# A change to a kernel

A Trainium2 kernel in Tile. Each change is traced through the code before it is run; then its result is given, and at the end why.

## The inputs

From the reference program:

~~~python
D_MODEL = 1024
BATCH = 1
SEQ = 256
DEPTH = 2
GRID_W = 64
CTX_LEN = 256
ATT_HEADS = 8
ATT_HEAD_DIM = 64
ATT_QK_DIM = ATT_HEADS * 2 * ATT_HEAD_DIM
ATT_V_DIM = ATT_HEADS * 2 * ATT_HEAD_DIM
Q_BLOCK = 128
ROPE_BASE = 10000.0
ROPE_PAIRS = ATT_HEAD_DIM // 4
SSD_D_INNER = 2 * D_MODEL
SSD_HEAD_DIM = 64
SSD_HEADS = SSD_D_INNER // SSD_HEAD_DIM
SSD_GROUPS = 8
SSD_STATE = 128
SSD_CONV = 5
SSD_CHUNK = 128
SSD_CONV_DIM = SSD_D_INNER + 2 * SSD_GROUPS * SSD_STATE
D_FF = 4 * D_MODEL
N_BRANCH = 2
N_MOD = 6
IN_DIM = 2 * ATT_QK_DIM + ATT_V_DIM + SSD_D_INNER + SSD_CONV_DIM + 2 * SSD_HEADS + N_BRANCH * D_MODEL
kernel_name = 'hybrid_diffattn_ssd_dit_trunk'
~~~

The reference program's inputs, by name, type and shape:

~~~text
x: float32 [1, 256, 1024]
c: float32 [1, 1024]
ctx: float32 [1, 256, 1024]
c_ctx: float32 [1024]
ada_w: float32 [2, 1024, 6144]
ada_b: float32 [2, 6144]
norm_mix_g: float32 [2, 1024]
w_in: float32 [2, 1024, 11328]
conv_w: float32 [2, 5, 4096]
conv_b: float32 [2, 4096]
dt_bias_f: float32 [2, 32]
dt_bias_b: float32 [2, 32]
a_log_f: float32 [2, 32]
a_log_b: float32 [2, 32]
ssd_d: float32 [2, 32]
ssd_norm_g: float32 [2, 2048]
lambda_q1: float32 [2, 64]
lambda_k1: float32 [2, 64]
lambda_q2: float32 [2, 64]
lambda_k2: float32 [2, 64]
attn_subln_g: float32 [2, 128]
w_attn_o: float32 [2, 1024, 1024]
w_ssd_o: float32 [2, 2048, 1024]
w_out: float32 [2, 1024, 1024]
norm_mlp_g: float32 [2, 1024]
w_mlp1: float32 [2, 1024, 4096]
w_mlp2: float32 [2, 4096, 1024]
final_norm_g: float32 [1024]
~~~

## The kernel

This version passes the check below. Parts that the changes do not touch are left out, as marked.

~~~python
import math
from contextlib import ExitStack
import numpy as np
import concourse.bass as bass
import concourse.tile as tile
from concourse import mybir
from concourse._compat import with_exitstack
F32 = mybir.dt.float32
F32R = mybir.dt.float32r
BF16 = mybir.dt.bfloat16
I32 = mybir.dt.int32
AF = mybir.ActivationFunctionType
ALU = mybir.AluOpType
AX = mybir.AxisListType
PSUM = bass.MemoryType.PSUM
DRAM = bass.MemoryType.DRAM
P = 128
D = 1024
KD = D // P
SEQ = 256
TOK = 512
NT = 4
DEPTH = 2
G = 8
HPG = 4
HD = 64
KF = 4
NV = 8 + 8 + 16 + 160 + 32 + 16 + 1 + 48
VB = 272
@with_exitstack
def trunk(ctx, tc, x_in, c_in, ada_w, wt, wb, pv, rows, consts, fin_g, out):
    nc = tc.nc
    V, A, PE, GP = nc.vector, nc.scalar, nc.tensor, nc.gpsimd
    pool = lambda name, bufs=1, **kw: ctx.enter_context(tc.tile_pool(name=name, bufs=bufs, **kw))
    cp = pool("cp")
    wp = pool("wp")
    hp = pool("hp")
# ... lines 38 to 49 stand in the diff
    def S_tile(i, n=TOK):
        return sp.tile([P, n], F32, tag=f"S{i}", name=f"S{i}")
    def raw_tile(src, n):
        raw = wp.tile([P, n], F32, tag="raw", name="raw", bufs=4)
        nc.sync.dma_start(raw, src)
        return raw
    def load_w(src, n=D, eng=None):
        raw = raw_tile(src, n)
        hi = wp.tile([P, n], F32R, tag="whi", name="whi", bufs=3)
        A.copy(hi, raw)
        lo = wp.tile([P, n], F32R, tag="wlo", name="wlo", bufs=2)
        (eng or GP).tensor_sub(lo, raw, hi.bitcast(F32))
        return hi, lo
    def mm3(ps, w, xs, n, first=True, last=True):
        hi, lo = w
        nk = len(xs)
        for k, (xh, xl) in enumerate(xs):
            ks = slice(k * P, (k + 1) * P)
            PE.matmul(ps, lhsT=hi[:, ks], rhs=xh[:, :n], start=first and k == 0, stop=False)
            PE.matmul(ps, lhsT=hi[:, ks], rhs=xl[:, :n], start=False, stop=False)
            PE.matmul(ps, lhsT=lo[:, ks], rhs=xh[:, :n], start=False, stop=last and k == nk - 1)
    def rsqrt_small(pl, y, x, shp):
        t = pl.tile(shp, F32, tag="nwt", name="nwt", bufs=2)
        V.tensor_scalar(t.bitcast(I32), x.bitcast(I32), 1, None, op0=ALU.logical_shift_right)
        V.tensor_scalar(y.bitcast(I32), t.bitcast(I32), -1.0, float(0x5F3759DF), op0=ALU.mult, op1=ALU.add)
        V.tensor_scalar(x, x, -0.5, None, op0=ALU.mult)
        for _ in range(3):
# ... lines 77 to 117 stand in the diff
    def make_h(pl, xs, rb, aff, bof, T):
        hs = []
        for k in range(KD):
            t = pl.tile([P, T], F32, tag="ht", name="ht", bufs=3)
            V.tensor_mul(t, xs[k][:, :T], rb)
            V.tensor_scalar(t[:, 0:SEQ], t[:, 0:SEQ], aff[:, k, 0:1], bof[:, k, 0:1], op0=ALU.mult, op1=ALU.add)
            if T > SEQ:
                A.activation(t[:, SEQ:T], t[:, SEQ:T], AF.Identity, scale=aff[:, k, 1:2], bias=bof[:, k, 1:2])
            hi = hp.tile([P, TOK], F32R, tag=f"hh{k}", name=f"hh{k}")
            A.copy(hi[:, :T], t)
            lo = hp.tile([P, TOK], F32R, tag=f"hl{k}", name=f"hl{k}")
# ... lines 129 to 155 stand in the diff
        nc.sync.dma_start(t, pv[l])
# ... lines 157 to 166 stand in the diff
        T = TOK if full else SEQ
        ntq = T // P
        chunks = (2, 3, 0, 1) if full else (0, 1)
# ... lines 170 to 175 left out
        lay = ExitStack()
        lp = lay.enter_context(tc.tile_pool(name=f"lp{l}", bufs=1))
        pvl = pvs[l]
        nmg, nlg, sng = pvl[:, 0:8], pvl[:, 8:16], pvl[:, 16:32]
        cw, cb, dch, subg = pvl[:, 32:192], pvl[:, 192:224], pvl[:, 224:240], pvl[:, 240:241]
        modc = modcs[l]
        ada_bias(l, 0, 16, 2)
# ... lines 183 to 189 stand in the diff
            x_spill = []
            for k in range(KD):
                d = dp.tile([P, T], F32, tag=f"xd{k}", name=f"xd{k}")
                nc.sync.dma_start(d, xs[k][:, :T])
                x_spill.append(d)
        ph = ExitStack()
        wk = ph.enter_context(tc.tile_pool(name=f"wk{l}", bufs=1))
        def tmp(tag="th", bufs=3, n=TOK):
            return wk.tile([P, n], F32, tag=tag, name=tag, bufs=bufs)
# ... lines 199 to 204 left out
        V.tensor_reduce(lams, lamp, axis=AX.X, op=ALU.add)
        A.activation(lams, lams, AF.Exp)
        neglam = wk.tile([P, 1], F32, name="neglam")
        V.scalar_tensor_tensor(out=neglam, in0=lams[:, 1:2], scalar=-lam_init, in1=lams[:, 0:1],
                               op0=ALU.add, op1=ALU.subtract)
        subs = wk.tile([P, 1], F32, name="subs")
        V.tensor_scalar(subs, subg, 1.0 - lam_init, None, op0=ALU.mult)
        u = tmp()[:, :NT * 64].rearrange("p (t h) -> p t h", t=NT)
        vt = [[None, None] for _ in range(NT)]
        KP = ((0, 3), (3, 6), (6, 8))
        for j in range(4):
            psv = []
            for t in range(NT):
# ... lines 218 to 224 stand in the diff
                hi, lo = load_w(wb[l, :, o:o + (b - a) * VB], n=(b - a) * VB)
                for t in range(NT):
                    for k in range(a, b):
                        xh, xl = hs[k]
                        r = slice((k - a) * VB, (k - a + 1) * VB)
                        ts_ = slice(t * P, (t + 1) * P)
                        ps = psv[t]
                        PE.matmul(ps[:, :VB], lhsT=xh[:, ts_], rhs=hi[:, r], start=k == 0, stop=False)
# ... lines 233 to 251 left out
        V.scalar_tensor_tensor(out=e, in0=u, scalar=-1.0, in1=u, op0=ALU.mult, op1=ALU.max)
        A.activation(e, e, AF.Exp, scale=-1.0)
        V.tensor_scalar(s2, e, 2.0, None, op0=ALU.add)
# ... lines 255 to 258 left out
        for q in (13, 11, 9, 7, 5, 3, 1):
            V.tensor_mul(dt, dt, s2)
            V.tensor_scalar(dt, dt, 1.0 / q, None, op0=ALU.add)
        V.tensor_scalar(u, u, 0.0, None, op0=ALU.max)
        V.tensor_scalar(e, e, 2.0, None, op0=ALU.mult)
        V.tensor_mul(dt, dt, e)
        V.tensor_add(dt, dt, u)
        ea = wk.tile([P, 64], F32, name="ea")
        A.activation(ea, rowt[:, 64:128], AF.Exp)
# ... lines 268 to 277 stand in the diff
        for dst, mf, mb in ((ecs, Um, Lm), (wst, SLm, SUm), (cdec, ones, ones)):
            ps = pm.tile([P, NT, 64], F32, tag="m", name="ps_cs")
# ... lines 280 to 285 stand in the diff
        V.tensor_scalar(dt4, dt, 0.25, None, op0=ALU.mult)
        dch5 = wk.tile([P, 16], F32, name="dch5")
# ... lines 288 to 294 stand in the diff
            ps = pp.tile([P, TOK], F32, tag="pp", name=name)
            mm3(ps[:, :n], w, hs, n)
            return ps
        def conv_silu(ps, wi, n, tag, bufs):
            ns = n // SEQ
            a = wk.tile([P, TOK], F32, tag=tag, name=tag, bufs=bufs)
            A.activation(a[:, :n], ps[:, :n], AF.Identity, scale=cw[:, wi * 5 + 2:wi * 5 + 3], bias=cb[:, wi:wi + 1])
            av = a[:, :n].rearrange("p (s t) -> p s t", s=ns)
            pv_ = ps[:, :n].rearrange("p (s t) -> p s t", s=ns)
            for j in (0, 1, 3, 4):
                sh = j - 2
                d0, d1 = max(0, -sh), SEQ - max(0, sh)
                V.scalar_tensor_tensor(out=av[:, :, d0:d1], in0=pv_[:, :, d0 + sh:d1 + sh],
                                       scalar=cw[:, wi * 5 + j:wi * 5 + j + 1], in1=av[:, :, d0:d1],
                                       op0=ALU.mult, op1=ALU.add)
            t = tmp()
# ... lines 311 to 317 stand in the diff
            osb = wk.tile([P, 4, P], F32, tag="osb", name="osb", bufs=1)
            tq = list(range(ntq))
            ets = {}
            ats = {}
            def span(t):
                return (0, TOK) if t < 2 else (SEQ, SEQ)
            def scores(t):
                koff, nk = span(t)
# ... lines 326 to 334 stand in the diff
                    A.activation(ex[:, :nk], ps[:, :nk], AF.Exp, scale=0.125, bias=mx[:, c:c + 1],
                                 accum_out=s0a[:, t:t + 1] if c == 0 else mx[:, 2:3])
                    es.append(ex)
                V.reciprocal(mx[:, 3:4], mx[:, 2:3])
                V.scalar_tensor_tensor(out=mx[:, 3:4], in0=mx[:, 3:4], scalar=s0a[:, t:t + 1], in1=neglam,
                                       op0=ALU.mult, op1=ALU.mult)
                V.scalar_tensor_tensor(out=es[0][:, :nk], in0=es[1][:, :nk], scalar=mx[:, 3:4], in1=es[0][:, :nk],
                                       op0=ALU.mult, op1=ALU.add)
                ets[t] = es[0]
            def atr(t):
                koff, nk = span(t)
                pt = pm.tile([P, TOK], F32, tag="m", name="ps_at")
                for kt in range(nk // P):
                    PE.transpose(pt[:, kt * P:(kt + 1) * P], ets[t][:, kt * P:(kt + 1) * P], ident)
                aT = tmp("aT", 2)
                A.copy(aT[:, :nk], pt[:, :nk])
                ats[t] = aT
            def pvm(t):
                koff, nk = span(t)
                po = pm.tile([P, P], F32, tag="m", name="ps_o")
                for kt in range(nk // P):
                    PE.matmul(po, lhsT=ats[t][:, kt * P:(kt + 1) * P], rhs=vt[kt + koff // P][half][:, hc:hc + P],
                              start=kt == 0, stop=kt == nk // P - 1)
                A.activation(osb[:, t, :], po, AF.Square, accum_out=ssa[:, t:t + 1])
                A.copy(osb[:, t, :], po)
            def onorm():
                n = slice(0, ntq)
                y = wk.tile([P, 4], F32, tag="ya", name="ya", bufs=2)
                V.scalar_tensor_tensor(out=s0a[:, n], in0=s0a[:, n], scalar=1e-6, in1=s0a[:, n], op0=ALU.mult, op1=ALU.mult)
                V.scalar_tensor_tensor(out=s0a[:, n], in0=ssa[:, n], scalar=1.0 / P, in1=s0a[:, n], op0=ALU.mult, op1=ALU.add)
                rsqrt_small(wk, y[:, n], s0a[:, n], [P, ntq])
                for t in tq:
                    A.activation(osb[:, t, :], osb[:, t, :], AF.Copy, scale=y[:, t:t + 1])
            def oT():
                pt = pm.tile([P, TOK], F32, tag="m", name="ps_oT")
                for t in tq:
                    PE.transpose(pt[:, t * P:(t + 1) * P], osb[:, t, :], ident)
                if g % 2 == 0:
                    att_d.append(dp.tile([P, 2, T], F32, tag=f"att{g // 2}", name=f"att{g // 2}"))
                ao = tmp("yz", 2)
                A.activation(ao[:, :T], pt[:, :T], AF.Copy, scale=subs)
                nc.sync.dma_start(att_d[g // 2][:, g % 2, :], ao[:, :T])
            xtok = wk.tile([P, NT, 2 * P], F32, tag="xtok", name="xtok")
            btok = wk.tile([P, NT, P], F32, tag="btok", name="btok")
# ... lines 379 to 385 stand in the diff
                    for t in range(NT):
                        PE.transpose(pt[:, t, :], x2[i][:, t * P:(t + 1) * P], ident)
                    A.mul(xtok[:, :, i * P:(i + 1) * P], pt, 0.5)
                pt = pm.tile([P, NT, P], F32, tag="m", name="ps_bt")
                for t in range(NT):
# ... lines 391 to 397 stand in the diff
            def state(t, d, nxt):
                ps = pm.tile([P, HPG, HD], F32, tag="m", name="ps_st")
# ... lines 400 to 420 stand in the diff
                PE.matmul(pcb, lhsT=b2[:, tk], rhs=c2[:, tk], start=True, stop=True)
                cbu = wk.tile([P, P], F32, tag="cbu", name="cbu", bufs=2)
                V.tensor_mul(cbu, pcb, Um)
                cbl = wk.tile([P, P], F32, tag="cbl", name="cbl", bufs=2)
                V.tensor_mul(cbl, pcb, Lm)
                M = wk.tile([P, HPG, P], F32, tag="M", name="M", bufs=2)
                for h in range(HPG):
                    A.activation(M[:, h, :], cbu, AF.Copy, scale=dt4[:, t, 4 * g + h:4 * g + h + 1])
                    V.scalar_tensor_tensor(out=M[:, h, :], in0=cbl, scalar=dt4[:, t, 32 + 4 * g + h:33 + 4 * g + h],
                                           in1=M[:, h, :], op0=ALU.mult, op1=ALU.add)
# ... lines 431 to 457 stand in the diff
                    pt = pm.tile([P, TOK], F32, tag="m", name="ps_yT")
# ... lines 459 to 467 stand in the diff
                    else:
                        sq = tmp()
                        A.activation(sq[:, :T], yz[:, :T], AF.Square)
                        V.tensor_add(ssacc, ssacc, sq[:, :T])
                yz_d.append(yd)
            if full:
                toks(); scores(0); xdec(2, 0); xdec(3, 1); rbuild(2); yield
                cbm(2); state(2, 0, 3); state(3, 1, 2); scores(1); xdec(3, 0); xdec(2, 1); yield
                seg(2); rbuild(3); atr(0); state(3, 0, 0); state(2, 1, 1); cbm(3); scores(2); xdec(0, 0); xdec(1, 1); yield
                seg(3); rbuild(0); pvm(0); atr(1); state(0, 0, 1); state(1, 1, 0); ych(2); scores(3); yield
# ... lines 478 to 495 stand in the diff
                if next(gen, 0) == 0:
                    live.remove(gen)
        def rope(raw, qk):
            sw = tmp("sw", 1).rearrange("p (a n) -> p a n", a=2)
            for b in range(4):
                nc.sync.dma_start(sw[b * 32:(b + 1) * 32], raw[(b ^ 1) * 32:(b ^ 1) * 32 + 32])
# ... lines 502 to 507 stand in the diff
                step()
                x2.append(conv_silu(proj(TOK), 2 * g + i, TOK, f"x2{i}", 2))
            step()
            b2 = conv_silu(proj(TOK), 16 + g, TOK, "b2", 2)
            step()
            c2 = conv_silu(proj(T), 24 + g, T, "c2", 2)
            raw = tmp("rw", 1).rearrange("p (a n) -> p a n", a=2)
            qk = wk.tile([P, 2, TOK], F32, tag="qk", name="qk", bufs=1)
            for i in range(2):
                step()
                n = T if i == 0 else TOK
                ps = proj(n)
# ... lines 520 to 537 stand in the diff
            ps = proj(T)
            t = S_tile(f, T)
            A.activation(t, ps[:, :T], AF.Tanh, scale=0.5)
# ... lines 541 to 548 stand in the diff
        def pair_split(r, dst, scale):
            for i in range(2):
                rv = r[:, i * T:(i + 1) * T]
                if scale is not None:
                    V.tensor_scalar(rv, rv, scale[:, i:i + 1], None, op0=ALU.mult)
                hi, lo = dst(i)
                A.copy(hi, rv)
                (V if i == 0 else GP).tensor_sub(lo, rv, hi.bitcast(F32))
                yield hi, lo
        def h_pair(k):
            hi = hp.tile([P, TOK], F32R, tag=f"hh{k}", name=f"hh{k}")
            lo = hp.tile([P, TOK], F32R, tag=f"hl{k}", name=f"hl{k}")
            return hi[:, :T], lo[:, :T]
        def y_pair(k):
            hi = yp.tile([P, T], F32R, name=f"yh{k}")
            lo = yp.tile([P, T], F32R, name=f"yl{k}")
            return hi, lo
        tgs, att, yzs = [], [], []
        for f in range(KD):
            ps = proj(T)
# ... lines 569 to 574 stand in the diff
        for f in range(KD):
            w = next_w()
            pa = pp.tile([P, TOK], F32, tag="pp", name="ps_ao")
            mm3(pa[:, :T], w, att, T)
# ... lines 579 to 585 stand in the diff
        for f in range(KD):
            t = tgs[f]
            V.scalar_tensor_tensor(out=t, in0=t, scalar=1.0, in1=rbs_sb, op0=ALU.add, op1=ALU.mult)
            pa = pp.tile([P, TOK], F32, tag="pp", name="ps_so")
# ... lines 590 to 601 stand in the diff
        V.tensor_scalar(mod2h, modc[:, 16:24, 0:ns], 0.5, None, op0=ALU.mult)
        aff2 = lp.tile([P, KD, ns], F32, name="aff2")
# ... lines 604 to 609 stand in the diff
            nc.sync.dma_start(xt, x_spill[f])
            w = next_w()
            ps = pp.tile([P, TOK], F32, tag="pp", name="ps_out")
            mm3(ps[:, :T], w, mg, T)
            for s, a, b in segs:
# ... lines 615 to 625 stand in the diff
            cnt[0] += 1
            return V if not full and cnt[0] % 3 == 0 else GP
        for q in range(KF):
            rs = []
            for j in range(8):
                ps = proj(T, alt())
                r = mp.tile([P, T], F32, tag="r", name="r", bufs=3)
                V.tensor_scalar(r, ps[:, :T], 0.0, None, op0=ALU.max)
                V.tensor_mul(r, r, ps[:, :T])
                hi = mp.tile([P, TOK], F32R, tag=f"rh{j}", name=f"rh{j}", bufs=2)
                lo = mp.tile([P, TOK], F32R, tag=f"rl{j}", name=f"rl{j}", bufs=2)
# ... lines 637 to 644 stand in the diff
                w = next_w(alt())
                ps = pp.tile([P, TOK], F32, tag="pp", name="ps_m2")
                mm3(ps[:, :T], w, rs, T)
                for s, a, b in segs:
# ... lines 649 to 658 stand in the diff
                nc.sync.dma_start(out[:, f, :], xs[f])
        lay.close()
def _tiles(w):
    kt, n = w.shape[0] // P, w.shape[1] // P
    return w.reshape(kt, P, n, P).transpose(2, 1, 0, 3)
def _layout(inp):
    f = lambda a: np.ascontiguousarray(np.asarray(a))
    inp = {k: np.asarray(v) for k, v in inp.items()}
# ... lines 667 to 673 left out
    for l in range(DEPTH):
# ... lines 675 to 680 left out
        so = _tiles(inp["w_ssd_o"][l]).reshape(8, P, 2, 8, P).transpose(0, 2, 1, 3, 4)
        wo = _tiles(inp["w_out"][l])
        m1 = _tiles(inp["w_mlp1"][l])
# ... lines 684 to 690 stand in the diff
        t += list(wo)
        for i in range(KF):
            t += list(m1[8 * i:8 * i + 8]) + list(m2[i])
        wts.append(np.stack(t).reshape(len(t), P, D))
        dv = np.concatenate([wi[:, 9216:9280], wi[:, 2048:3072]], 1)
        wbs.append(dv.reshape(KD, P, 4, VB).transpose(1, 2, 0, 3).reshape(P, 4 * KD * VB))
# ... lines 697 to 703 left out
        rws.append(np.broadcast_to(rw, (P, 384)))
    arr["wt"], arr["wb"], arr["pv"], arr["rows"] = f(np.stack(wts)), f(np.stack(wbs)), f(np.stack(pvs)), f(np.stack(rws))
    i = np.arange(P)
    r, cidx = i[:, None], i[None, :]
    masks = [r == cidx, r <= cidx, r >= cidx, r > cidx, r < cidx, r >= 0 * cidx]
    tok = np.arange(SEQ)
    inv = np.float32(10000.0) ** (-np.arange(16, dtype=np.float32) / 16)
# ... lines 711 to 717 stand in the diff
def kernel(**inputs):
    import concourse.bacc as bacc
    from concourse.bass_utils import run_bass_kernel_spmd
# ... lines 721 to 723 left out
    out = nc.dram_tensor("out", (P, KD, SEQ), F32, kind="ExternalOutput").ap()
# ... lines 725 to 729 left out
~~~

## The check

Each version is built for the chip and then run in the instruction-level simulator with its race detector on. The run must end, and the outputs must be finite and agree with the reference within bounds. A version can fail by a data race, a semaphore race, a deadlock, NaN or inf, wrong values, a read of memory that it has not written, or a refusal by the build. The simulator fills memory that was never written with NaN and refuses most reads of bytes that still belong to an earlier tile. Tile gives a tile its slot at its first write; tiles of one tag take their slots in the order in which the code first writes them, while other ready work may be reordered; a deadlock over slots is found when the kernel is built. The race detector takes semaphore waits and drains, with what follows from them, as order. Queue order serves between TensorE's matmuls and transposes, except in the row-tile case below; on another engine it does not order a compute instruction's write after an earlier compute instruction's read, whatever the distance. It also counts as data races, when nothing orders them, two engines on one PSUM bank and 32-partition quadrant, reads included; two matmuls from different row tiles of one tiling mode into one bank and quadrant; and two Pool instructions in which different Q7 cores both read or both write the same 16 partitions, the cores being counted from each operand's start partition. A wait on an engine's compute instruction covers its earlier compute instructions. Most reads of SBUF or PSUM bytes last written under another tensor's name are refused, padding included.

## Change 1, to the kernel above

~~~diff
--- before.py
+++ after.py
@@ -38,12 +38,10 @@
     sp = pool("sp")
     dp = pool("dp", space=DRAM)
     pp = pool("pp", bufs=3, space=PSUM)
-    psc = pool("psc", bufs=2, space=PSUM)
-    pm = pool("pm", bufs=3, space=PSUM)
+    pm = pool("pm", bufs=5, space=PSUM)
     onecol = cp.tile([P, 1], F32, name="onecol")
     V.memset(onecol, 1.0)
-    cact = cp.tile([P, 2, D], F32, name="cact")
-    nc.sync.dma_start(cact, c_in)
+    cact_d = dp.tile([P, 2, D], F32, name="cact_d")
     modcs = []
     for l in range(DEPTH):
         modcs.append(cp.tile([P, 48, 2], F32, name=f"modc{l}"))
@@ -77,41 +75,48 @@
             V.tensor_mul(t, y, y)
             V.tensor_mul(t, t, x)
             V.scalar_tensor_tensor(out=y, in0=t, scalar=1.5, in1=y, op0=ALU.add, op1=ALU.mult)
-    def rstd_bc(pl, acc, T, scale, eps):
+    def rstd_bc(pl, parts, T, scale, eps, table=False):
         nt = T // P
         ps = pm.tile([P, nt], F32, tag="m", name="ps_ss")
         for t in range(nt):
-            PE.matmul(ps[:, t:t + 1], lhsT=acc[:, t * P:(t + 1) * P], rhs=onecol, start=True, stop=True)
+            for i, a in enumerate(parts):
+                PE.matmul(ps[:, t:t + 1], lhsT=a[:, t * P:(t + 1) * P], rhs=onecol, start=i == 0,
+                          stop=i == len(parts) - 1)
         m = pl.tile([P, nt], F32, tag="nm", name="nm")
+        y = pl.tile([P, nt], F32, tag="ny", name="ny")
         V.tensor_scalar(m, ps, scale, eps, op0=ALU.mult, op1=ALU.add)
-        y = pl.tile([P, nt], F32, tag="ny", name="ny")
-        rsqrt_small(pl, y, m, [P, nt])
+        if table:
+            A.activation(m, m, AF.Sqrt)
+            V.reciprocal(y, m)
+        else:
+            rsqrt_small(pl, y, m, [P, nt])
         pb = pm.tile([P, T], F32, tag="m", name="ps_bc")
         for t in range(nt):
             PE.matmul(pb[:, t * P:(t + 1) * P], lhsT=y[:, t:t + 1].to_broadcast([P, P]), rhs=ident,
                       start=True, stop=True)
         return pb
-    def sumsq(pl, accs, src, T, first):
-        if first:
+    def sumsq(pl, accs, src, T, f):
+        if f == 0:
             A.activation(accs, src, AF.Square)
-        else:
-            sq = pl.tile([P, T], F32, tag="sq", name="sq", bufs=2)
-            A.activation(sq, src, AF.Square)
-            V.tensor_add(accs, accs, sq)
-    def ada(l, tiles, streams, split=()):
+            return [accs]
+        sq = pl.tile([P, T], F32, tag="sq", name="sq", bufs=2)
+        A.activation(sq, src, AF.Square)
+        if f == KD - 1:
+            return [accs, sq]
+        V.tensor_add(accs, accs, sq)
+        return [accs]
+    def ada(pl, ca, l, tiles, streams, split=(), load=None):
         for f in tiles:
-            raw = raw_tile(ada_w[l, f], D)
+            raw = (load or raw_tile)(ada_w[l, f], D)
             for s in streams:
-                junk = cp.tile([P, D], BF16, tag="junk", name="junk")
+                junk = pl.tile([P, D], BF16, tag="junk", name="junk", bufs=2)
                 if f in split:
-                    pr = raw if s == streams[-1] else S_pair()
-                    GP.tensor_mul(pr, raw, cact[:, s, :])
+                    pr = pl.tile([P, D], F32, tag="prod", name="prod", bufs=2)
+                    GP.tensor_mul(pr, raw, ca[:, s, :])
                     A.activation(junk, pr, AF.Copy, accum_out=modcs[l][:, f, s:s + 1])
                 else:
-                    V.tensor_tensor_reduce(out=junk, in0=raw, in1=cact[:, s, :], scale=1.0, scalar=0.0,
+                    V.tensor_tensor_reduce(out=junk, in0=raw, in1=ca[:, s, :], scale=1.0, scalar=0.0,
                                            op0=ALU.mult, op1=ALU.add, accum_out=modcs[l][:, f, s:s + 1])
-    def S_pair():
-        return wp.tile([P, D], F32R, tag="whi", name="whi", bufs=3).bitcast(F32)
     def ada_bias(l, f0, f1, ns):
         V.tensor_tensor(modcs[l][:, f0:f1, 0:ns], modcs[l][:, f0:f1, 0:ns],
                         pvs[l][:, 241 + f0:241 + f1].unsqueeze(2).to_broadcast([P, f1 - f0, ns]), op=ALU.add)
@@ -129,27 +134,36 @@
             GP.tensor_sub(lo[:, :T], t, hi[:, :T].bitcast(F32))
             hs.append((hi, lo))
         return hs
-    xs = []
-    for k in range(KD):
-        t = S_tile(k)
-        nc.sync.dma_start(t, x_in[:, k, :])
-        xs.append(t)
     npool = ctx.enter_context(tc.tile_pool(name="np", bufs=1))
     acc = npool.tile([P, TOK], F32, tag="acc", name="acc")
     with tc.tile_pool(name="t0", bufs=1) as t0:
+        cact = t0.tile([P, 2, D], F32, name="cact")
+        nc.sync.dma_start(cact, c_in)
         for s in range(2):
             ct = t0.tile([P, D], F32, tag="ct", name="ct", bufs=2)
             A.activation(ct, cact[:, s, :], AF.Tanh, scale=0.5)
+            V.tensor_scalar(cact[:, s, :], cact[:, s, :], 0.5, None, op0=ALU.mult)
             V.scalar_tensor_tensor(out=cact[:, s, :], in0=ct, scalar=1.0, in1=cact[:, s, :], op0=ALU.add, op1=ALU.mult)
-            GP.tensor_scalar(cact[:, s, :], cact[:, s, :], 0.5, None, op0=ALU.mult)
-        ada(0, range(0, 16), (0, 1), split=(1, 4, 7, 10, 13))
+        def early_raw(src, n):
+            raw = t0.tile([P, n], F32, tag="eraw", name="eraw", bufs=11)
+            nc.sync.dma_start(raw, src)
+            return raw
+        ada(t0, cact, 0, range(0, 16), (0, 1), split=(0, 3, 6, 9, 12), load=early_raw)
+        xs = []
         for k in range(KD):
-            sumsq(t0, acc, xs[k], TOK, k == 0)
-    cst = cp.tile([P, 6 * P + 512], F32, name="cst")
+            t = S_tile(k)
+            nc.sync.dma_start(t, x_in[:, k, :])
+            xs.append(t)
+        for k in range(KD):
+            parts = sumsq(t0, acc, xs[k], TOK, k)
+        V.tensor_add(acc, acc, parts[1])
+        nc.sync.dma_start(cact_d, cact)
+    cst = cp.tile([P, 6 * P + 544], F32, name="cst")
     nc.sync.dma_start(cst, consts)
     ident, Um, Lm, SLm, SUm, ones = (cst[:, i * P:(i + 1) * P] for i in range(6))
     cos = cst[:, 6 * P:6 * P + 256]
     sin = cst[:, 6 * P + 256:6 * P + 512]
+    ind = cst[:, 6 * P + 512:6 * P + 544]
     pvs = []
     for l in range(DEPTH):
         t = cp.tile([P, NV], F32, name=f"pv{l}")
@@ -157,10 +171,6 @@
         pvs.append(t)
     fing = cp.tile([P, KD], F32, name="fing")
     nc.sync.dma_start(fing, fin_g)
-    SLr = cp.tile([P, P], F32R, name="SLr")
-    V.tensor_copy(SLr, SLm)
-    SUr = cp.tile([P, P], F32R, name="SUr")
-    V.tensor_copy(SUr, SUm)
     x_spill = [x_in[:, k, :] for k in range(KD)]
     for l in range(DEPTH):
         full = l < DEPTH - 1
@@ -183,7 +193,8 @@
         aff1 = lp.tile([P, KD, 2], F32, name="aff1")
         V.scalar_tensor_tensor(out=aff1, in0=modc[:, 8:16, :], scalar=1.0,
                                in1=nmg.unsqueeze(2).to_broadcast([P, KD, 2]), op0=ALU.add, op1=ALU.mult)
-        rb = rstd_bc(lp, acc, TOK, 1.0 / D, 1e-6)
+        if l == 0:
+            rb = rstd_bc(lp, [acc], TOK, 1.0 / D, 1e-6)
         with tc.tile_pool(name=f"t1{l}", bufs=1) as t1:
             hs = make_h(t1, xs, rb, aff1, modc[:, 0:8, :], TOK)
         if l > 0:
@@ -218,7 +229,7 @@
                 if t < 2:
                     ps = pp.tile([P, TOK], F32, tag="pp", name="ps_v")
                 else:
-                    ps = psc.tile([P, TOK], F32, tag="sc", name="ps_v2")
+                    ps = pm.tile([P, TOK], F32, tag="m", name="ps_v2")
                 psv.append(ps)
             for a, b in KP:
                 o = j * KD * VB + a * VB
@@ -268,10 +279,6 @@
         V.tensor_scalar(ea, ea, -1.0, None, op0=ALU.mult)
         dta = t256("aT", 2)
         V.tensor_mul(dta, dt, ea.unsqueeze(1).to_broadcast([P, NT, 64]))
-        dth = wk.tile([P, NT, 64], F32R, name="dth")
-        V.tensor_copy(dth, dta)
-        dtl = wk.tile([P, NT, 64], F32R, name="dtl")
-        V.tensor_sub(dtl, dta, dth.bitcast(F32))
         ecs = wk.tile([P, NT, 64], F32, name="ecs")
         wst = wk.tile([P, NT, 64], F32, name="wst")
         cdec = wk.tile([P, NT, 64], F32, name="cdec")
@@ -280,6 +287,27 @@
             PE.matmul(ps[:, :, 0:32], lhsT=mf, rhs=dta[:, :, 0:32], start=True, stop=True)
             PE.matmul(ps[:, :, 32:64], lhsT=mb, rhs=dta[:, :, 32:64], start=True, stop=True)
             A.activation(dst, ps, AF.Exp)
+        lts, csrs = [], []
+        for d in range(2):
+            ps = pm.tile([P, NT, P], F32, tag="m", name="ps_ct")
+            rep = tmp("es", 4).rearrange("p (t l) -> p t l", t=NT)
+            for t in range(NT):
+                V.tensor_copy(rep[:, t, :].rearrange("p (a h) -> p a h", a=4),
+                              dta[:, t, 32 * d:32 * d + 32].unsqueeze(1).to_broadcast([P, 4, 32]))
+                PE.matmul(ps[:, t, :], lhsT=rep[:, t, :], rhs=(Um, Lm)[d], start=True, stop=True)
+            csr = wk.tile([P, NT, P], F32R, name=f"csr{d}")
+            A.copy(csr, ps)
+            lo = tmp("th", 3).rearrange("p (t l) -> p t l", t=NT)
+            V.tensor_sub(lo, ps, csr.bitcast(F32))
+            lt = wk.tile([P, NT, P], F32R, name=f"lt{d}")
+            o64 = ones[0:64].unsqueeze(1).to_broadcast([64, NT, P])
+            A.copy(lt[0:64], o64)
+            A.mul(lt[64:96], csr[64:96].bitcast(F32), -1.0)
+            A.mul(lt[96:128], lo[96:128], -1.0)
+            A.copy(csr[32:64], lo[32:64])
+            A.copy(csr[64:128], ones[64:128].unsqueeze(1).to_broadcast([64, NT, P]))
+            lts.append(lt)
+            csrs.append(csr)
         V.tensor_mul(wst, wst, dt)
         V.tensor_scalar(ecs, ecs, 0.5, None, op0=ALU.mult)
         dt4 = wk.tile([P, NT, 64], F32, name="dt4")
@@ -288,7 +316,7 @@
         V.tensor_scalar(dch5, dch, 0.5, None, op0=ALU.mult)
         sng5 = lp.tile([P, 16], F32, name="sng5")
         V.tensor_scalar(sng5, sng, 0.5, None, op0=ALU.mult)
-        ssacc = lp.tile([P, T], F32, name="ssacc")
+        ssacc = npool.tile([P, TOK], F32, tag="acc", name="ssacc")[:, :T]
         yz_d, att_d = [], []
         def proj(n, eng=None, name="ps_p"):
             w = next_w(eng)
@@ -311,7 +339,7 @@
             A.activation(t[:, :n], a[:, :n], AF.Tanh, scale=0.5)
             V.scalar_tensor_tensor(out=a[:, :n], in0=t[:, :n], scalar=1.0, in1=a[:, :n], op0=ALU.add, op1=ALU.mult)
             return a
-        def mixer(g, x2, b2, c2, qk, z2):
+        def mixer(g, x2, b2, c2, qts):
             half, hc = g // 4, (g % 4) * P
             s0a = wk.tile([P, 4], F32, tag="s0a", name="s0a", bufs=2)
             ssa = wk.tile([P, 4], F32, tag="ssa", name="ssa", bufs=2)
@@ -326,9 +354,12 @@
                 es = []
                 mx = wk.tile([P, 4], F32, tag="mx", name="mx", bufs=4)
                 for c in range(2):
-                    ps = psc.tile([P, TOK], F32, tag="sc", name="ps_sc")
-                    PE.matmul(ps[:, :nk], lhsT=qk[c * HD:(c + 1) * HD, 0, t * P:(t + 1) * P],
-                              rhs=qk[c * HD:(c + 1) * HD, 1, koff:koff + nk], start=True, stop=True)
+                    ps = pm.tile([P, TOK], F32, tag="m", name="ps_sc")
+                    r = slice(c * HD, (c + 1) * HD)
+                    PE.matmul(ps[:, :nk], lhsT=qts[c][:, 0, t * P:(t + 1) * P], rhs=qts[c][:, 1, koff:koff + nk],
+                              start=True, stop=False)
+                    PE.matmul(ps[:, :nk], lhsT=qts[c][r, 0, t * P:(t + 1) * P], rhs=qts[2][r, koff:koff + nk],
+                              start=False, stop=True)
                     V.tensor_reduce(mx[:, c:c + 1], ps[:, :nk], axis=AX.X, op=ALU.max)
                     V.tensor_scalar(mx[:, c:c + 1], mx[:, c:c + 1], -0.125, None, op0=ALU.mult)
                     ex = tmp("es", 4)
@@ -379,7 +410,8 @@
             hf = slice(4 * g, 4 * g + 4)
             hb = slice(32 + 4 * g, 36 + 4 * g)
             Hs, xds, cbs, Es, Ms, Rs = {}, {}, {}, {}, {}, {}
-            ysb = wk.tile([P, NT, HPG, HD], F32, tag="ysb", name="ysb")
+            ysb = wk.tile([P, ntq, HPG, HD], F32, tag="ysb", name="ysb")
+            y1 = wk.tile([P, 2, T], F32, tag="y1", name="y1")
             def toks():
                 for i in range(2):
                     pt = pm.tile([P, NT, P], F32, tag="m", name="ps_xt")
@@ -391,7 +423,7 @@
                     PE.transpose(pt[:, t, :], b2[:, t * P:(t + 1) * P], ident)
                 A.mul(btok, pt, 0.5)
             def xdec(t, d):
-                xd = wk.tile([P, HPG, HD], F32, tag="xd", name="xd", bufs=3)
+                xd = wk.tile([P, HPG, HD], F32, tag="xd", name="xd", bufs=2)
                 V.tensor_tensor(xd, xtok[:, t, :].rearrange("p (h e) -> p h e", h=HPG),
                                 wst[:, t, hf if d == 0 else hb].unsqueeze(2).to_broadcast([P, HPG, HD]), op=ALU.mult)
                 xds[t, d] = xd
@@ -400,21 +432,22 @@
                 PE.matmul(ps, lhsT=btok[:, t, :], rhs=xds[t, d], start=True, stop=True)
                 hh = hf if d == 0 else hb
                 if nxt not in Hs:
-                    Hs[nxt] = wk.tile([P, 2, HPG, HD], F32, tag=f"H{nxt}", name=f"H{nxt}")
-                H = Hs[nxt]
+                    Hs[nxt] = wk.tile([P, 2, HPG, HD] if nxt < 2 else [P, HPG, HD], F32, tag=f"H{nxt}", name=f"H{nxt}")
+                H = Hv(nxt, d)
                 if t == (2, 3)[d]:
-                    A.copy(H[:, d], ps)
+                    A.copy(H, ps)
                 else:
-                    V.tensor_tensor(H[:, d], Hs[t][:, d], cdec[:, t, hh].unsqueeze(2).to_broadcast([P, HPG, HD]), op=ALU.mult)
-                    V.tensor_add(H[:, d], H[:, d], ps)
+                    V.tensor_tensor(H, Hv(t, d), cdec[:, t, hh].unsqueeze(2).to_broadcast([P, HPG, HD]), op=ALU.mult)
+                    V.tensor_add(H, H, ps)
+            def Hv(t, d):
+                return Hs[t][:, d] if t < 2 else Hs[t]
             def rbuild(t):
-                for d, mk in enumerate(((1, -1), (-1, 1))):
-                    for src in (dth, dtl):
-                        R = wk.tile([P, HPG, P], F32R, tag="R", name="R", bufs=4)
-                        GP.affine_select(R, src[:, t, hf if d == 0 else hb].bitcast(F32).unsqueeze(2).to_broadcast([P, HPG, P]),
-                                         pattern=[[0, HPG], [mk[0], P]], compare_op=ALU.is_ge, fill=0.0, base=0,
-                                         channel_multiplier=mk[1])
-                        Rs.setdefault(t, []).append(R)
+                for d in range(2):
+                    R = wk.tile([P, HPG, P], F32R, tag="R", name="R", bufs=4)
+                    for h in range(HPG):
+                        GP.tensor_scalar(R[:, h, :], csrs[d][:, t, :].bitcast(F32), ind[:, 4 * g + h:4 * g + h + 1], None,
+                                         op0=ALU.mult)
+                    Rs.setdefault(t, []).append(R)
             def cbm(t):
                 tk = slice(t * P, (t + 1) * P)
                 pcb = pm.tile([P, P], F32, tag="m", name="ps_cb")
@@ -431,27 +464,38 @@
                 Ms[t] = M
             def seg(t):
                 E = wk.tile([P, HPG, P], F32, tag="E", name="E", bufs=1)
-                pse = pm.tile([P, HPG, P], F32, tag="m", name="ps_sg")
-                for i, lhs in enumerate((SLr, SLr, SUr, SUr)):
-                    PE.matmul(pse, lhsT=lhs, rhs=Rs[t][i], start=i == 0, stop=i == 3)
-                A.activation(E, pse, AF.Exp)
+                pss = []
+                for d in range(2):
+                    pse = pm.tile([P, HPG, P], F32, tag="m", name="ps_sg")
+                    PE.matmul(pse, lhsT=lts[d][:, t, :], rhs=Rs[t][d], start=True, stop=True)
+                    pss.append(pse)
+                A.copy(E, pss[0])
+                V.tensor_tensor(E, E, pss[1], op=ALU.min)
+                A.activation(E, E, AF.Exp)
                 V.tensor_mul(Ms[t], Ms[t], E)
             def ych(t):
                 tk = slice(t * P, (t + 1) * P)
                 M = Ms[t]
-                py = pm.tile([P, HPG, HD], F32, tag="m", name="ps_y")
+                py = pm.tile([P, 2, P], F32, tag="m", name="ps_y")
                 for h in range(HPG):
-                    PE.matmul(py[:, h, :], lhsT=M[:, h, :], rhs=xtok[:, t, h * HD:(h + 1) * HD], start=True, stop=True)
+                    o = (h % 2) * HD
+                    PE.matmul(py[o:o + HD, h // 2, :], lhsT=xtok[:, t, h * HD:(h + 1) * HD], rhs=M[:, h, :],
+                              start=True, stop=True)
                 dirs = [d for d in range(2) if not ((t == 2 and d == 0) or (t == 3 and d == 1))]
                 pz = pm.tile([P, 2, HPG, HD], F32, tag="m", name="ps_z")
                 d0, d1 = dirs[0], dirs[-1] + 1
-                PE.matmul(pz[:, d0:d1], lhsT=c2[:, tk], rhs=Hs[t][:, d0:d1], start=True, stop=True)
-                A.copy(ysb[:, t], py)
+                PE.matmul(pz[:, d0:d1], lhsT=c2[:, tk], rhs=Hs[t] if t >= 2 else Hs[t][:, d0:d1], start=True, stop=True)
+                for i in range(2):
+                    V.scalar_tensor_tensor(out=y1[:, i, tk], in0=x2[i][:, tk], scalar=dch5[:, 2 * g + i:2 * g + i + 1],
+                                           in1=py[:, i, :], op0=ALU.mult, op1=ALU.add)
                 for h in range(HPG):
                     for d in dirs:
-                        V.scalar_tensor_tensor(out=ysb[:, t, h, :], in0=pz[:, d, h, :],
-                                               scalar=ecs[:, t, d * 32 + 4 * g + h:d * 32 + 4 * g + h + 1],
-                                               in1=ysb[:, t, h, :], op0=ALU.mult, op1=ALU.add)
+                        w = ecs[:, t, d * 32 + 4 * g + h:d * 32 + 4 * g + h + 1]
+                        if d == dirs[0]:
+                            A.activation(ysb[:, t, h, :], pz[:, d, h, :], AF.Copy, scale=w)
+                        else:
+                            V.scalar_tensor_tensor(out=ysb[:, t, h, :], in0=pz[:, d, h, :], scalar=w,
+                                                   in1=ysb[:, t, h, :], op0=ALU.mult, op1=ALU.add)
             def yout():
                 yd = dp.tile([P, 2, T], F32, tag=f"yz{g}", name=f"yz{g}")
                 for i in range(2):
@@ -459,9 +503,8 @@
                     for t in tq:
                         PE.transpose(pt[:, t * P:(t + 1) * P], ysb[:, t, 2 * i:2 * i + 2, :], ident)
                     yz = tmp("yz", 2)
-                    V.scalar_tensor_tensor(out=yz[:, :T], in0=x2[i][:, :T], scalar=dch5[:, 2 * g + i:2 * g + i + 1],
-                                           in1=pt[:, :T], op0=ALU.mult, op1=ALU.add)
-                    V.tensor_mul(yz[:, :T], yz[:, :T], z2[i][:, :T])
+                    V.tensor_add(yz[:, :T], y1[:, i, :], pt[:, :T])
+                    V.tensor_mul(yz[:, :T], yz[:, :T], z2s[g][i][:, :T])
                     nc.sync.dma_start(yd[:, i, :], yz[:, :T])
                     if g == 0 and i == 0:
                         A.activation(ssacc, yz[:, :T], AF.Square)
@@ -478,18 +521,20 @@
                 cbm(0); pvm(1); atr(2); ych(3); yield
                 seg(0); rbuild(1); cbm(1); pvm(2); atr(3); yield
                 seg(1); pvm(3); ych(0); yield
-                onorm(); ych(1); yield
-                oT(); yout()
+                ych(1); onorm(); yield
+                oT(); yield
+                yout()
             else:
-                toks(); scores(0); xdec(2, 0); xdec(3, 1); rbuild(0); yield
-                state(2, 0, 3); state(3, 1, 2); xdec(3, 0); xdec(2, 1); yield
-                cbm(0); scores(1); yield
-                state(3, 0, 0); state(2, 1, 1); xdec(0, 0); xdec(1, 1); seg(0); rbuild(1); atr(0); yield
-                state(0, 0, 1); state(1, 1, 0); cbm(1); yield
-                pvm(0); atr(1); seg(1); yield
+                toks(); xdec(2, 0); xdec(3, 1); rbuild(0); yield
+                scores(0); state(2, 0, 3); state(3, 1, 2); xdec(3, 0); xdec(2, 1); yield
+                cbm(0); scores(1); state(3, 0, 0); state(2, 1, 1); yield
+                xdec(0, 0); xdec(1, 1); seg(0); rbuild(1); atr(0); yield
+                state(0, 0, 1); state(1, 1, 0); cbm(1); atr(1); yield
+                pvm(0); seg(1); yield
                 ych(0); pvm(1); yield
                 onorm(); ych(1); yield
-                oT(); yout()
+                oT(); yield
+                yout()
         live = []
         def step():
             for gen in list(live):
@@ -502,6 +547,28 @@
             V.tensor_mul(qk[:, :, 0:SEQ], raw, cos.unsqueeze(1).to_broadcast([P, 2, SEQ]))
             GP.tensor_mul(sw, sw, sin.unsqueeze(1).to_broadcast([P, 2, SEQ]))
             V.tensor_add(qk[:, :, 0:SEQ], qk[:, :, 0:SEQ], sw)
+            q0 = wk.tile([P, 2, TOK], F32R, tag="q0", name="q0")
+            q1 = wk.tile([P, 2, TOK], F32R, tag="q1", name="q1")
+            kl = wk.tile([P, TOK], F32R, tag="kl", name="kl")
+            lo, up = slice(0, HD), slice(HD, P)
+            for dst, a, b in ((q0, lo, up), (q1, up, lo)):
+                A.copy(dst[a, 0, :T], qk[a, 0, :T])
+                V.tensor_sub(dst[b, 0, :T], qk[a, 0, :T], dst[a, 0, :T].bitcast(F32))
+                A.copy(dst[a, 1, :], qk[a, 1, :])
+                GP.tensor_sub(kl[a, :], qk[a, 1, :], dst[a, 1, :].bitcast(F32))
+                A.copy(dst[b, 1, :], qk[a, 1, :])
+            return q0, q1, kl
+        z2s = {}
+        def zproj(g):
+            z2s[g] = []
+            for i in range(2):
+                step()
+                ps = proj(T)
+                t = tmp()
+                A.activation(t[:, :T], ps[:, :T], AF.Tanh, scale=0.5)
+                z = wk.tile([P, T], F32, tag=f"z2{i}", name=f"z2{i}")
+                V.scalar_tensor_tensor(out=z, in0=t[:, :T], scalar=1.0, in1=ps[:, :T], op0=ALU.add, op1=ALU.mult)
+                z2s[g].append(z)
         for g in range(G):
             x2 = []
             for i in range(2):
@@ -520,18 +587,11 @@
                 A.copy(raw[:, i, :], ps[:, 0:SEQ])
                 if n > SEQ:
                     A.copy(qk[:, i, SEQ:], ps[:, SEQ:])
-            rope(raw, qk)
-            z2 = []
-            for i in range(2):
-                step()
-                ps = proj(T)
-                t = tmp()
-                A.activation(t[:, :T], ps[:, :T], AF.Tanh, scale=0.5)
-                z = wk.tile([P, TOK], F32, tag=f"z2{i}", name=f"z2{i}", bufs=2)
-                V.scalar_tensor_tensor(out=z[:, :T], in0=t[:, :T], scalar=1.0, in1=ps[:, :T], op0=ALU.add, op1=ALU.mult)
-                z2.append(z)
-            live.append(mixer(g, x2, b2, c2, qk, z2))
-            ada(l, range(16 + 4 * g, 20 + 4 * g), (0, 1) if full else (0,))
+            qts = rope(raw, qk)
+            if g:
+                zproj(g - 1)
+            live.append(mixer(g, x2, b2, c2, qts))
+        zproj(G - 1)
         m1 = []
         for f in range(KD):
             step()
@@ -541,8 +601,19 @@
             m1.append(t)
         while live:
             step()
-        ada_bias(l, 16, 48, 2 if full else 1)
         ph.close()
+        late = ExitStack()
+        todo = []
+        if full:
+            lt_pool = late.enter_context(tc.tile_pool(name="late", bufs=1))
+            cact = lt_pool.tile([P, 2, D], F32, name="cact2")
+            nc.sync.dma_start(cact, cact_d)
+            todo = [(0, f, (0, 1)) for f in range(16, 48)] + [(1, f, (0, 1)) for f in range(16)]
+            todo += [(1, f, (0,)) for f in range(16, 48)]
+        def more_ada(n=1):
+            for _ in range(min(n, len(todo))):
+                al, f, st = todo.pop(0)
+                ada(lt_pool, cact, al, (f,), st)
         gp = ExitStack()
         gpool = gp.enter_context(tc.tile_pool(name=f"gp{l}", bufs=2))
         yp = gp.enter_context(tc.tile_pool(name=f"yp{l}", bufs=1))
@@ -569,6 +640,7 @@
             t = yp.tile([P, T], F32, name=f"gs{f}")
             A.activation(t, ps[:, :T], AF.Tanh, scale=0.5)
             tgs.append(t)
+            more_ada()
         for j in range(4):
             r = raw_tile(att_d[j].rearrange("p a t -> p (a t)"), 2 * T)
             att += pair_split(r, lambda i: h_pair(2 * j + i), None)
@@ -579,7 +651,8 @@
             V.scalar_tensor_tensor(out=m1[f], in0=m1[f], scalar=1.0, in1=pa[:, :T], op0=ALU.add, op1=ALU.mult)
             r = raw_tile(yz_d[f].rearrange("p a t -> p (a t)"), 2 * T)
             yzs += pair_split(r, lambda i: y_pair(2 * f + i), sng5[:, 2 * f:2 * f + 2])
-        rbs = rstd_bc(lp, ssacc, T, 0.25 / 2048.0, 1e-6)
+            more_ada()
+        rbs = rstd_bc(lp, [ssacc], T, 0.25 / 2048.0, 1e-6)
         rbs_sb = gpool.tile([P, T], F32, name="rbs_sb", bufs=1)
         A.copy(rbs_sb, rbs)
         mg = []
@@ -590,12 +663,15 @@
             for q in range(2):
                 w = next_w()
                 mm3(pa[:, :T], w, yzs[8 * q:8 * q + 8], T, first=q == 0, last=q == 1)
+                more_ada()
             V.tensor_mul(t, t, pa[:, :T])
             V.tensor_add(t, t, m1[f])
             hi, lo = h_pair(f)
             A.copy(hi, t)
             V.tensor_sub(lo, t, hi.bitcast(F32))
             mg.append((hi, lo))
+        if full:
+            ada_bias(0, 16, 48, 2)
         segs = [(0, 0, SEQ)] + ([(1, SEQ, TOK)] if full else [])
         ns = len(segs)
         mod2h = lp.tile([P, KD, ns], F32, name="mod2h")
@@ -604,6 +680,7 @@
         V.scalar_tensor_tensor(out=aff2, in0=modc[:, 32:40, 0:ns], scalar=1.0,
                                in1=nlg.unsqueeze(2).to_broadcast([P, KD, ns]), op0=ALU.add, op1=ALU.mult)
         xs = []
+        warm = lp.tile([P, 1], F32, name="warm")
         acc = npool.tile([P, TOK], F32, tag="acc", name="acc")
         for f in range(KD):
             xt = S_tile(f, T)
@@ -615,11 +692,13 @@
                 V.scalar_tensor_tensor(out=xt[:, a:b], in0=ps[:, a:b], scalar=mod2h[:, f, s:s + 1], in1=xt[:, a:b],
                                        op0=ALU.mult, op1=ALU.add)
             xs.append(xt)
-            sumsq(gpool, acc[:, :T], xt, T, f == 0)
+            parts = sumsq(gpool, acc[:, :T], xt, T, f)
+            if f == 2:
+                A.activation(warm, acc[:, 0:1], AF.Sqrt)
+        ml = ExitStack()
+        rb = rstd_bc(lp, parts, T, 1.0 / D, 1e-6, table=True)
         gp.close()
-        ml = ExitStack()
         mp = ml.enter_context(tc.tile_pool(name=f"mp{l}", bufs=1))
-        rb = rstd_bc(lp, acc, T, 1.0 / D, 1e-6)
         hs = make_h(mp, xs, rb, aff2, modc[:, 24:32, :], T)
         cnt = [0]
         def alt():
@@ -637,8 +716,7 @@
                 A.copy(hi[:, :T], r)
                 V.tensor_sub(lo[:, :T], r, hi[:, :T].bitcast(F32))
                 rs.append((hi, lo))
-                if full and j % 2 == 0:
-                    ada(l + 1, range(4 * q + j // 2, 4 * q + j // 2 + 1), (0, 1))
+                more_ada()
             if q == KF - 1:
                 acc = npool.tile([P, TOK], F32, tag="acc", name="acc")
             for f in range(KD):
@@ -649,10 +727,15 @@
                     V.scalar_tensor_tensor(out=xs[f][:, a:b], in0=ps[:, a:b], scalar=modc[:, 40 + f, s:s + 1],
                                            in1=xs[f][:, a:b], op0=ALU.mult, op1=ALU.add)
                 if q == KF - 1:
-                    sumsq(mp, acc[:, :T], xs[f], T, f == 0)
+                    parts = sumsq(mp, acc[:, :T], xs[f], T, f)
+                elif f % 2:
+                    more_ada()
+        if full:
+            ada_bias(1, 16, 48, 1)
+        rb = rstd_bc(npool, parts, T, 1.0 / D, 1e-6, table=True)
         ml.close()
+        late.close()
         if not full:
-            rb = rstd_bc(lp, acc, T, 1.0 / D, 1e-6)
             for f in range(KD):
                 V.tensor_mul(xs[f], xs[f], rb)
                 A.activation(xs[f], xs[f], AF.Copy, scale=fing[:, f:f + 1])
@@ -684,7 +767,9 @@
         m2 = _tiles(inp["w_mlp2"][l]).reshape(8, P, KF, 8, P).transpose(2, 0, 1, 3, 4)
         t = []
         for g in range(G):
-            t += [x[2 * g], x[2 * g + 1], b[g], c[g], q[g], k[g], z[2 * g], z[2 * g + 1]]
+            t += [x[2 * g], x[2 * g + 1], b[g], c[g], q[g], k[g]]
+            t += [z[2 * g - 2], z[2 * g - 1]] if g else []
+        t += [z[14], z[15]]
         t += list(ga) + list(gs) + list(ao)
         for i in range(KD):
             t += [so[i, 0], so[i, 1]]
@@ -711,7 +796,7 @@
     ang = np.concatenate([(tok // 64).astype(np.float32)[:, None] * inv, (tok % 64).astype(np.float32)[:, None] * inv], 1)
     cs, sn = np.cos(ang).T, np.sin(ang).T
     arr["consts"] = f(np.concatenate([m.astype(np.float32) for m in masks]
-                                     + [np.tile(cs, (4, 1)), np.concatenate([-sn, sn, -sn, sn], 0)], 1).astype(np.float32))
+                                     + [np.tile(cs, (4, 1)), np.concatenate([-sn, sn, -sn, sn], 0), np.tile(np.eye(32), (4, 1))], 1).astype(np.float32))
     arr["fin_g"] = f(cols(inp["final_norm_g"]))
     return arr
 _ORDER = ["x_in", "c_in", "ada_w", "wt", "wb", "pv", "rows", "consts", "fin_g"]
~~~

### Trace

1. The hunks, in diff order.
 - Pools: `psc` goes and `pm` gets 5 banks. `cact_d` is a DRAM copy of the conditioning.
 - `rstd_bc` takes a list of parts and may use Sqrt. `sumsq` returns parts. `ada` takes a pool and a conditioning tile.
 - `t0` holds `cact` and tag `eraw`. `cst` gains 32 columns, `ind`. `SLr` and `SUr` go.
 - `rb` is carried over from the previous layer. `ps_v2` uses tag `m`.
 - `csr{d}` and `lt{d}` replace `dth` and `dtl`. `ssacc` moves to `npool`.
 - Scores use `q0`, `q1`, `kl`. `ysb`, `y1`, `xd`, `H2`, `H3`, `R`, `seg`, `ych` and `yout` change, and so does the stage order.
 - `rope` splits q and k. `zproj` runs one head group late.
 - `more_ada` and `todo` take over all late ada work. The host weight order and the constants change.

2. PSUM: `pp` has 3 banks and `pm` 5, so 8 in all, the bank count per partition. The V phase takes two `m` tiles for t=2,3. `seg` takes two `m` tiles, which fits.

3. `rstd_bc`: for each column t, `start=i == 0` and `stop` on the last part. Column t's group closes before t+1 starts. As PSUM — Partial Sum Buffer states, `first_mm` clears bits and not data, so finished columns survive. The `sq` part lives in `gpool` or `mp`, and both calls come before `gp.close()` and `ml.close()`. At start-up `V.tensor_add(acc, acc, parts[1])` folds it. Closed.

4. Tag `acc`, one buffer: the initial acc is last read in layer 0's `rstd_bc`, `ssacc` is first written in group 0's `yout`, and the new acc is written after `rbs`. Each predecessor has had its last read in code order by then.

5. Does the segment product give the same exponent? `rep` repeats the 32 heads four times, so `ps` row m holds the prefix (Um) or suffix (Lm) sum of head m%32. `csr` rows 0:32 hold hi, 32:64 lo, 64:128 ones. `lt` rows 0:64 hold ones, 64:96 minus hi, 96:128 minus lo. `A.mul(lt[64:96], csr[64:96]...)` stands before the overwrite of `csr[64:128]`. With `ind` = eye(32) tiled four times, row k feeds head k%32 only. The sum is cs[l]-cs[s]. dta is negative, so forward is <=0 for l>=s and >=0 for l<s, and backward is the mirror. `ALU.min` picks the needed side and no exponent overflows. `V.tensor_tensor(E, E, pss[1])` has one PSUM input. Values hold.

6. Scores. `q0[lo,0]` = q hi, `q0[up,0]` = q residual, and both halves of `q0[:,1]` = k hi. The K=128 matmul gives (qhi+qlo)·khi, and the K=64 one adds qhi·klo from rows r. `q1` mirrors this. Could the two matmuls race in one bank? One uses all 128 rows and the other a 64-row tile, so they are not two row tiles of one tiling mode. The c=0 and c=1 products have separate tiles. A small doubt stays.

7. `ych`: `py[o:o+HD, h//2, :]` with lhsT 128x64 and rhs 128x128 gives [64,128], the transposed y. Column halves are separate quadrants. For h=2 the start clears bits only, and the data of h=0 stays. `pz[:, 1:2]` takes `Hs[2]`, which `state(3,1,2)` wrote. `Hs[3]` holds d=0. Each has 256 elements.

8. Stages: both variants yield nine times and run `yout` on the tenth step. An iteration with g>0 gives 8 steps. Mixer g gets steps 1 to 8 in iteration g+1 and `yout` at step 2 of g+2. `z2s[g]` is filled at steps 7 and 8 of iteration g+1. `xd` with 2 buffers: two are made, read by `state`, then two more. `x2` of g is last read at step 8, and `xtok` is rewritten at step 9. These hold.

9. Tail: `zproj(7)` with i=0 follows mixer 6's step 9, so the write of `z20` waits for `yout(6)`, which the code issues one `step()` later. Is that a slot cycle? `yout(6)` needs a `m` tile, a `yz` tile and one `th` tile. The pending projection holds one `pp` bank and one of three `th` slots. `yout(6)` does not depend on the waiting write, and ready work may go past it. No cycle.

10. Host order: x, x, b, c, q, k, then z[2g-2], z[2g-1] for g>0, then z14, z15. That equals the `next_w` calls.

11. The ada work: who writes every column of `modcs`? Before layer 0, `ada(t0, cact, 0, range(0, 16), ...)` writes columns 0..15 of `modcs[0]`. The per-group `ada(l, range(16 + 4 * g, ...))` and the MLP `ada(l + 1, ...)` are gone. `todo` has 32 entries (0,16..47), 16 entries (1,0..15) and 32 entries (1,16..47), 80 in all. `more_ada()` pops one per call.

12. Pops before `ada_bias(0, 16, 48, 2)`: the `gs` loop 8, the `ps_ao` loop 8, and the `ps_so` loop 8 x 2 = 16. Total 32, exactly (0,16..47). Layer 0 is complete, and 48 entries remain.

13. Pops in the MLP: in the j loop one per j, 8 x 4 = 32. In the f loop the call stands under `elif f % 2:` behind `if q == KF - 1:`, so only q=0,1,2 with f=1,3,5,7, which is 12. At q=3 the first branch is taken for all eight f. Total 44, and 48 - 44 = 4 remain.

14. Does another call drain them? The `ps_out` loop has none, the code from `gs` to `late.close()` is all printed, and no flush stands before `ada_bias(1, 16, 48, 1)`. In layer 1 `full` is false, so `todo` is empty. The list order makes the leftovers (1,44), (1,45), (1,46), (1,47).

15. Are those bytes written otherwise? `modcs.append(cp.tile([P, 48, 2], ...))` has no memset, and only the `accum_out` of `ada` fills it. `ada_bias` reads and rewrites `modcs[l][:, f0:f1, 0:ns]`. With f0=16, f1=48, ns=1 that reads `modcs[1][:, 44:48, 0]`, which nothing has written. Later layer 1 uses `modc[:, 40 + f, s:s + 1]` for f=4..7 as the MLP gate, so the bytes also reach the output.

16. Weighing: the row-tile question of step 6 and the tail of step 9 are only possible faults. SBUF totals cannot be formed from the printed lines. The missing four pops occur on every schedule, at the end of layer 0. The forecast is a read of never-written memory in `ada_bias(1, 16, 48, 1)`, with NaN behind it if the read itself were let through.

Verdict before the run: it reads memory that it has not written, or goes out of bounds (chance of passing: 4 in 100).

### Result

The version read memory that it had not written, or went out of bounds.

~~~text
RuntimeError: Attempt to read data for sbuf tensor modc1_79 (id: 8) accessed memory that's partially uninitialized
~~~

## Trying a fix

Steps 12 to 15 found it. The message's `modc1_79` is the tile `modc1`, `modcs[1]`; "partially uninitialized" fits `ada_bias(1, 16, 48, 1)` reading columns 44 to 47 of stream 0. The repair must supply four pops, and `elif` withholds exactly four at `q == KF - 1`.

~~~diff
--- before.py
+++ after.py
@@ -729,5 +729,5 @@
                 if q == KF - 1:
                     parts = sumsq(mp, acc[:, :T], xs[f], T, f)
-                elif f % 2:
+                if f % 2:
                     more_ada()
         if full:
~~~

The f loop now pops 4 x 4 = 16 entries, so the MLP takes 32 + 16 = 48, and with the earlier 32 all 80 entries of `todo` run before `ada_bias(1, 16, 48, 1)`. No tile or tag is added; the four pops reuse `raw`, `prod` and `junk` slots while `late` is open. The remaining risk is a fault that the early stop hid: a race report on the new score or `ych` products, or wrong values in layer 1. Chance of passing: 80 in 100.

The patched version passed the check.

The run confirms that popping at `q == KF - 1` too removes the refused read and that the printed change passes with it; the patched version was not run on a chip. The patch cures the fault, since the four missing products are now computed, and it gives up no part of the change. `more_ada(len(todo))` before `ada_bias(1, 16, 48, 1)` would also do. The forecast's "reuse `raw`, `prod` and `junk` slots" is wrong on `prod`: `more_ada` passes no `split`, so `ada` takes the `V.tensor_tensor_reduce` branch.

## Why change 1 failed

The deciding rule is that most reads of bytes never written are refused, the one in `ada_bias` included. It comes from the check's description and the message. Before the change, loop ranges covered the columns: `ada(l, range(16 + 4 * g, 20 + 4 * g), ...)` ran for every g, so no count of calls could fall short.

The code settles the harm on a chip: layer 1 multiplies by `modc[:, 40 + f, s:s + 1]`, so for f = 4 to 7 the gate would be leftover bytes plus bias. Not run.

The trace in hindsight. The forecast was right, and by the real cause. Steps 11 to 15 decided it, and they hold: the recount agrees, and the tensor in the message is the one named.

The doubts of step 6 (matmuls of different row extent in one bank) and step 9 (slot wait for `yout(6)`) stand in code that the patched version shares. Its pass settles both for the checker and the build; for the chip it settles nothing. The forecast rested on no guess; SBUF totals were left open in step 16, and the same pass settles that the tiles fit.

To carry over. When precomputation moves into a queue drained one item per call from scattered loops, count the entries against the calls actually reached under each branch, up to the first reader of the results. A guard such as `min(n, len(todo))` hides a surplus of calls, but nothing in it reports a shortage.
